# A change to a kernel

A Trainium2 kernel in raw Bass. Each change is traced through the code before it is run; then its result is given, and at the end why.

## The inputs

From the reference program:

~~~python
D_MODEL = 1024
BATCH = 1
SEQ = 1024
DEPTH = 2
CTX_LEN = 256
GRID_W = 64
HGRN_HEADS = 8
HGRN_HEAD_DIM = D_MODEL // HGRN_HEADS
CHUNK = 64
CONV_WIDTH = 3
FFN_HIDDEN = ((8 * D_MODEL + 3 * 256 - 1) // (3 * 256)) * 256
N_HGRN_LAYERS = (DEPTH + 1) // 2
N_CONV_LAYERS = DEPTH // 2
N_MOD = 6
EPS = 1e-6
F_FLOOR = 1e-6
kernel_name = "hybrid_hgrn2_shortconv_dit_trunk"
_drawn_inputs = setup_inputs
def setup_inputs(seed: int = 0) -> dict:
    key = jax.random.key(seed)
    ks = jax.random.split(key, 16)
    d = D_MODEL
    def nrm(k, shape, scale):
        return scale * jax.random.normal(k, shape, jnp.float32)
    return {
        "x": nrm(ks[0], (BATCH, SEQ, d), 1.0),
        "c": nrm(ks[1], (BATCH, d), 1.0),
        "ctx": nrm(ks[2], (BATCH, CTX_LEN, d), 1.0),
        "c_ctx": nrm(ks[3], (d,), 1.0),
        "ada_w": nrm(ks[4], (DEPTH, d, N_MOD * d), 0.5 * d ** -0.5),
        "ada_b": nrm(ks[5], (DEPTH, N_MOD * d), 0.01),
        "norm_w": 1.0 + nrm(ks[6], (DEPTH, 4, d), 0.05),
        "hgrn_w_in": nrm(ks[7], (N_HGRN_LAYERS, d, 5 * d), d ** -0.5),
        "hgrn_w_out": nrm(ks[8], (N_HGRN_LAYERS, d, d), d ** -0.5),
        "hgrn_gnorm": 1.0 + nrm(ks[9], (N_HGRN_LAYERS, HGRN_HEAD_DIM), 0.05),
        "hgrn_lb": 1.0 + nrm(ks[10], (N_HGRN_LAYERS, HGRN_HEADS * HGRN_HEAD_DIM), 0.5),
        "conv_w_in": nrm(ks[11], (N_CONV_LAYERS, d, 3 * d), d ** -0.5),
        "conv_w": nrm(ks[12], (N_CONV_LAYERS, CONV_WIDTH, d), CONV_WIDTH ** -0.5),
        "conv_w_out": nrm(ks[13], (N_CONV_LAYERS, d, d), d ** -0.5),
        "ffn_w_in": nrm(ks[14], (DEPTH, d, 2 * FFN_HIDDEN), d ** -0.5),
        "ffn_w_out": nrm(ks[15], (DEPTH, FFN_HIDDEN, d), FFN_HIDDEN ** -0.5),
    }
def setup_inputs(seed=0):
    import zlib
    import numpy as np
    out = dict(_drawn_inputs(seed))
    spreads = {}
    factors = {'ctx': 37.297, 'c_ctx': 26.881, 'hgrn_gnorm': 8.731}
    for name, (base, spread) in spreads.items():
        noise = np.random.default_rng([zlib.crc32(name.encode()), seed]).standard_normal(out[name].shape)
        drawn = base * np.exp(spread * noise) if base else spread * noise
        out[name] = __import__('jax').numpy.asarray(drawn.astype(out[name].dtype))
    for name, factor in factors.items():
        out[name] = (out[name] * factor).astype(out[name].dtype)
    return out
~~~

## The kernel

This version passes the check below. Parts that the changes do not touch are left out, as marked.

~~~python
from contextlib import ExitStack
import concourse.bass as bass
from concourse import mybir
F32 = mybir.dt.float32
F32R = mybir.dt.float32r
U8 = mybir.dt.uint8
ACT = mybir.ActivationFunctionType
ALU = mybir.AluOpType
P = 128
D = 1024
KB = D // P
SEQ, CTX = 1024, 256
HALF = 512
GRID_W = 64
HEADS = D // P
FFN = 2816
FFN_GROUPS = FFN // (2 * P)
LAT = SEQ // P
# ... lines 19 to 24 left out
FWD, BWD = 0, 1
# ... lines 26 to 29 left out
G_OUT = HEADS
G_CONV = G_OUT + 4
# ... lines 32 to 35 left out
N_HGRN_OUT = N_HEADS + HEADS * HEAD_PANELS
N_FFN0 = N_HGRN_OUT + KB
N_CONV = N_FFN0 + FFN_GROUPS * 6
N_CONV_OUT = N_CONV + KB * 3
N_FFN1 = N_CONV_OUT + KB
N_PANELS = N_FFN1 + FFN_GROUPS * 6
# ... lines 42 to 51 left out
NSQ = 2 * KB
BY_BLOCK = (0, 1, 5)
AFTER_FFN = (3, 7)
# ... lines 55 to 58 left out
def scan_readers(use):
# ... lines 60 to 69 left out
    if use < U_O:
        return [("state_b", STATE_OPS, STATE_AT[use - U_KVB] - 1)]
    if use < U_BC:
        return [("o_gated", 2, use - U_O)]
# ... lines 74 to 79 stand in the diff
    return t[i] if isinstance(i, int) else t[bass.ds(i, 1)].rearrange("o p n -> (o p) n")
def state_chunks(d):
    if d == FWD:
        return list(range(CHUNKS - 1))
    return list(range(CCH - 1, -1, -1)) + list(range(CHUNKS - 1, CCH, -1))
def build_trunk(nc, x, ctx, cond, ada, ada_bias, norm_w, lb_raw, gnorm, conv_w,
                w_hgrn_in, w_hgrn_out, w_conv_in, w_conv_out, w_ffn_in, w_ffn_out, out):
    base = (nc.sbuf_base + 31) // 32 * 32
    def at(name, kib, shape, dt=F32):
        return nc.alloc_sbuf_tensor_at(name, shape, dt, offset=base + int(kib * 1024))
    h_hi = at("h_hi", 0, [P, KB, SEQ], F32R)
    h_lo = at("h_lo", 32, [P, KB, SEQ], F32R)
    ada_first = at("ada_first", 0, [P, ADA_START, D])
    start_acc = at("start_acc", 184, [P, 2, ADA_START // ADA_GROUP, HALF])
    mix = at("mix", 64, [P, KB, SEQ])
    y = at("y", 64, [P, KB, SEQ])
    w_raw = at("w_raw", 96, [P, 2, D])
    w_hi = at("w_hi", 104, [P, 2, D], F32R)
    w_lo = at("w_lo", 112, [P, 2, D], F32R)
    ada_raw = at("ada_raw", 120, [P, 2, D])
# ... lines 100 to 103 left out
    scaled = at("scaled", 184, [P, 4, HALF])
    modulated = at("modulated", 192, [P, 4, HALF])
    squares = at("squares", 204, [P, 4, HALF])
# ... lines 107 to 138 left out
    def small(name, n):
        t = at(name, small_at[0], [P, n])
        small_at[0] += (4 * n + 31) // 32 * 32 / 1024
        return t
    ones = small("ones", 1)
    zero = small("zero", 1)
    cond_in = small("cond_in", 2 * KB)
    silu_cond = small("silu_cond", 2 * KB)
    bias = small("bias", 12 * KB)
    mods = small("mods", 12 * KB)
    cmods = small("cmods", 2 * KB)
    nw = small("nw", 8 * KB)
    lbr = small("lbr", KB)
    lb_exp = small("lb_exp", 3 * KB)
    lb = small("lb", KB)
    one_minus_lb = small("one_minus_lb", KB)
    gn = small("gn", 1)
    cw = small("cw", 3 * KB)
    in_scale = small("in_scale", 5 * KB)
    out_scale = small("out_scale", 4 * KB)
    var = small("var", KB)
    inv_var = small("inv_var", KB)
    rstd = small("rstd", KB)
# ... lines 162 to 167 stand in the diff
    ctx_mgr = ExitStack()
    with ctx_mgr:
        psum = ctx_mgr.enter_context(nc.psum_tensor("psum", [P, 8 * HALF], F32))
        names = """panel_loaded0 panel_loaded1 w_hi_done panel_split panel_started
            gemm_full gemm_evac ctx_full ctx_evac
# ... lines 173 to 179 stand in the diff
            gate_sig gs_ready o_squared o_gated o_sum_full ovar_done orstd_ready mix_ready mods_ready
            mix_hi mix_split
            hidden_done hidden_hi_done hidden_ready partial_full partial_evac y_zeroed
            conv_done""".split()
        S = {n: ctx_mgr.enter_context(nc.semaphore(n)) for n in names}
# ... lines 185 to 189 left out
        def bank(i, a=0, b=HALF):
            return psum[:, i * HALF + a:i * HALF + b]
# ... lines 192 to 194 left out
        sum_out = [bank(0 if norm in AFTER_FFN else 6, 0, KB) for norm in range(8)]
# ... lines 196 to 199 left out
        def chunk(t, c):
            return t[:, c * P:(c + 1) * P]
        def cols_of(half):
            return slice(half * HALF, (half + 1) * HALF)
# ... lines 204 to 207 left out
        def both(t, first, b):
            one = t[:, 0, first:first + P]
            width = t.shape[2]
            pattern = [list(one.ap[0]), [2 * b, P // (2 * b)], [width + b, 2], [1, b]]
            return bass.AP(tensor=one.tensor, offset=one.offset, ap=pattern)
        Q_HALF, K_HALF = (1, 0), (0, 1)
        def total_of(d, i):
            n = ALL >> i
# ... lines 216 to 221 stand in the diff
            def small_load(dst, src):
                sp.dma_start(dst, src).then_inc(S["small_loaded"], 16)
            def panel(n, slot, src):
                if not (isinstance(n, int) and n < 2):
                    sp.wait_ge(S["panel_split"], n - 1)
                sp.dma_start(w_raw[:, slot, :], src).then_inc(S[f"panel_loaded{slot}"], 16)
            def ada_panel(m, slot):
                if not (isinstance(m, int) and m < 2):
                    sp.wait_ge(S["ada_step"], m * 2 - 2)
                sp.dma_start(ada_raw[:, slot, :], pick(ada, m + ADA_START)).then_inc(S[f"ada_loaded{slot}"], 16)
# ... lines 232 to 287 left out
            with sp.Fori(0, KB // 2) as i:
                for e in range(2):
                    blk = i * 2 + e
                    for j in range(3):
                        panel(blk * 3 + (N_CONV + j), (e + j) % 2, pick(w_conv_in, blk * 3 + j))
                        for a in CONV_ADA[j]:
                            ada_panel(blk * ADA_GROUP + (ADA_GROUP * G_CONV + a), a % 2)
            stream(N_CONV_OUT, KB, w_conv_out)
            ffn_loads(N_FFN1, w_ffn_in[1], w_ffn_out[1])
            for half in range(2):
                for m in range(KB):
                    sp.wait_ge(S["x_updated"], updated(3, m, half))
# ... lines 300 to 302 left out
        def _(pool):
            pool.memset(ones[:, :], 1.0).then_inc(S["consts"], 1)
            pool.memset(zero[:, :], 0.0).then_inc(S["consts"], 1)
# ... lines 306 to 310 left out
            for n, (i, d) in enumerate((i, d) for i in range(LEVELS) for d in (FWD, BWD)):
# ... lines 312 to 314 left out
                                   pattern=[[-2 * b, P // (2 * b)], [0, b]], channel_multiplier=1
                                   ).then_inc(S["masks_f32"], 1)
                pool.wait_ge(S["masks_f32"], 2 * n + 1)
                pool.affine_select(out=m, in_=m, compare_op=ALU.is_ge, fill=0.0,
# ... lines 319 to 333 stand in the diff
                a, b = kb * P, (kb + 1) * P
                pe.matmul(out_ap, w_hi[:, slot, a:b], rhs_hi, start=first, stop=False)
                pe.matmul(out_ap, w_hi[:, slot, a:b], rhs_lo, start=False, stop=False)
                return pe.matmul(out_ap, w_lo[:, slot, a:b], rhs_hi, start=False, stop=last)
            def panel_begin(n):
                pe.wait_ge(S["panel_split"], n + 1)
            def gemm_blocks(n, o, slot, pair, operand_wait=None):
                for half in range(2):
                    dst = bank(2 * pair + half)
                    cols = slice(half * HALF, (half + 1) * HALF)
# ... lines 344 to 346 left out
                    for kb in range(KB):
                        if operand_wait is not None:
                            operand_wait(half, kb)
                        if half == 0 and kb == 0:
                            pe.matmul(dst, w_hi[:, slot, 0:P], h_hi[:, 0, cols], start=True,
                                      stop=False).then_inc(S["panel_started"], 1)
                            pe.matmul(dst, w_hi[:, slot, 0:P], h_lo[:, 0, cols], start=False, stop=False)
                            mm = pe.matmul(dst, w_lo[:, slot, 0:P], h_hi[:, 0, cols], start=False, stop=False)
                        else:
                            mm = products(dst, slot, kb, h_hi[:, kb, cols], h_lo[:, kb, cols],
# ... lines 357 to 360 left out
            def gemm_panel(n, o, slot, pair, operand_wait=None):
                for _ in gemm_blocks(n, o, slot, pair, operand_wait):
                    pass
            def pair_by_halves(n, o, operand_wait):
                for half in range(2):
                    for slot in range(2):
                        dst = bank(2 * half + slot)
                        if half == 0:
                            panel_begin(n + slot)
                        pe.wait_ge(S["gemm_evac"], o + 2 * half + slot + 1)
                        for kb in range(KB):
                            operand_wait(half, slot, kb)
                            rhs_hi, rhs_lo = h_hi[:, kb, cols_of(half)], h_lo[:, kb, cols_of(half)]
                            if kb == 0 and slot == half:
                                pe.matmul(dst, w_hi[:, slot, 0:P], rhs_hi, start=True,
                                          stop=False).then_inc(S["panel_started"], 1)
                                pe.matmul(dst, w_hi[:, slot, 0:P], rhs_lo, start=False, stop=False)
                                mm = pe.matmul(dst, w_lo[:, slot, 0:P], rhs_hi, start=False, stop=False)
# ... lines 379 to 395 stand in the diff
                for c in range(4 * half, 4 * half + 4):
                    mm = pe.matmul(bank(b, (c % 4) * P, (c % 4 + 1) * P), rstd[:, c:c + 1].broadcast_to([P, P]), ident[:, :],
                                   start=True, stop=True)
                mm.then_inc(S["bc_full"], 1)
            def ada_sums(g):
# ... lines 401 to 403 left out
                for j in range(ADA_GROUP):
                    mm = pe.matmul(ada_out[:, j:j + 1], ada_acc[:, j * P:(j + 1) * P], ones[:, :],
                                   start=True, stop=True)
                mm.then_inc(S["ada_summed"], 1)
            pe.sem_inc(S["scan_full"], SCAN_USES)
            pe.sem_inc(S["panel_started"], 1)
# ... lines 410 to 416 stand in the diff
                    for c in range(CCH):
                        mm = pe.matmul(csum_out[:, c:c + 1],
                                       chunk(squares[:, 2 * part + j // 2, :], (j % 2) * CCH + c), ones[:, :],
                                       start=(part == 0 and j == 0 and c == 0), stop=(part == 1 and j == 3),
                                       skip_group_check=True)
# ... lines 422 to 425 left out
            for c in range(CCH):
                mm = pe.matmul(bank(7, c * P, (c + 1) * P), crstd[:, c:c + 1].broadcast_to([P, P]),
                               ident[:, :], start=True, stop=True)
            mm.then_inc(S["cbc_full"], 1)
            for g in range(ADA_START // ADA_GROUP):
                for cond_of in range(2):
                    pe.wait_ge(S["start_step"], 16 * g + 15 + cond_of)
                    for j in range(ADA_GROUP):
                        c = 2 * (ADA_GROUP * g + j) + cond_of
                        mm = pe.matmul(ada_first_out[:, c:c + 1], start_acc[:, cond_of, g, j * P:(j + 1) * P],
                                       ones[:, :], start=True, stop=True)
            mm.then_inc(S["ada_first_done"], 1)
            pe.wait_ge(S["cscaled"], 1)
            def scan_use(hh, use):
                earlier = [u for u in range(use) if u % 2 == use % 2]
                if earlier:
                    for name, per_head, idx in scan_readers(earlier[-1]):
                        pe.wait_ge(S[name], hh * per_head + (credit[name] + idx + 1))
                else:
                    before = [u for u in range(SCAN_USES) if u % 2 == use % 2][-1]
                    for name, per_head, idx in scan_readers(before):
                        pe.wait_ge(S[name], hh * per_head + (credit[name] - per_head + idx + 1))
# ... lines 448 to 508 left out
            def head(gemm_of, parity, scan_of, first=False):
# ... lines 510 to 516 left out
                def steps():
# ... lines 518 to 520 left out
                    for i in range(HEAD_PANELS):
                        wait = (lambda half, kb: pe.wait_ge(S["h_ready"], KB * half + kb + 1)) if first and i == 0 else None
# ... lines 523 to 570 left out
            head(0, 0, None, first=True)
            with pe.Fori(0, HEADS // 2 - 1) as i:
                head(i * 2 + 1, 1, i * 2)
                head(i * 2 + 2, 0, i * 2 + 1)
            head(HEADS - 1, 1, HEADS - 2)
            head(None, 0, HEADS - 1)
# ... lines 577 to 624 stand in the diff
                        broadcast_rstd(norm, 1)
                return wait
            def ffn(f, n0, o0, wait, norm):
                def hidden_panels(n, o, first=0):
                    for j in range(first, FFN_HIDDEN_PANELS):
                        gemm_panel(n + j, o + 2 * j, j % 2, j % 2)
                def out_panels(n, grp, buf):
                    pe.wait_ge(S["hidden_ready"], grp * 4 + (4 * FFN_GROUPS * f + 4))
                    for j in range(FFN_OUT_PANELS):
                        panel_begin(n + j)
                        for m in range(4):
                            for half in range(2):
                                idx = j * 8 + m * 2 + half
                                cols = slice(half * HALF, (half + 1) * HALF)
                                dst = bank(4 + idx % 4)
                                pe.wait_ge(S["partial_evac"], grp * 16 + (16 * FFN_GROUPS * f + idx + 1))
                                for kb in range(2):
                                    a = (kb * 4 + m) * P
                                    mm = pe.matmul(dst, w_hi[:, j, a:a + P], hidden_hi[buf][:, kb, cols],
                                                   start=(kb == 0), stop=False)
                                    if m == 0 and half == 0 and kb == 0:
                                        mm.then_inc(S["panel_started"], 1)
                                    pe.matmul(dst, w_hi[:, j, a:a + P], hidden_lo[buf][:, kb, cols],
                                              start=False, stop=False)
                                    mm = pe.matmul(dst, w_lo[:, j, a:a + P], hidden_hi[buf][:, kb, cols],
                                                   start=False, stop=(kb == 1))
                                mm.then_inc(S["partial_full"], 1)
                def last_out_panels(n, grp, buf):
                    base_f = 16 * FFN_GROUPS * f + 16 * grp
                    pe.wait_ge(S["hidden_ready"], grp * 4 + (4 * FFN_GROUPS * f + 4))
                    for half in range(2):
                        cols = cols_of(half)
                        for j in range(FFN_OUT_PANELS):
                            if half == 0:
                                panel_begin(n + j)
                            for m in range(4):
                                idx = half * 8 + j * 4 + m
                                dst = bank(4 + idx % 4)
                                pe.wait_ge(S["partial_evac"], base_f + idx + 1)
                                for kb in range(2):
                                    a = (kb * 4 + m) * P
                                    mm = pe.matmul(dst, w_hi[:, j, a:a + P], hidden_hi[buf][:, kb, cols],
                                                   start=(kb == 0), stop=False)
                                    if m == 0 and half == j and kb == 0:
                                        mm.then_inc(S["panel_started"], 1)
                                    pe.matmul(dst, w_hi[:, j, a:a + P], hidden_lo[buf][:, kb, cols],
                                              start=False, stop=False)
# ... lines 672 to 683 stand in the diff
                with pe.Fori(0, (FFN_GROUPS - 1) // 2) as i:
                    for e in range(2):
                        hidden_panels(i * 12 + (n0 + 4 + 6 * e), i * 16 + (o0 + 8 + 8 * e))
                        out_panels(i * 12 + (n0 + 8 + 6 * e), i * 2 + e, e)
                last_out_panels(n0 + 6 * FFN_GROUPS - 2, FFN_GROUPS - 1, 0)
            out_projection(N_HGRN_OUT, O_HGRN_OUT, 1, 0, G_OUT)
            next_norm(2)
            ffn(0, N_FFN0, O_FFN0, start_wait(2, NSQ), 3)
            next_norm(4)
            def conv_block(blk, e, first=0):
                for j in range(first, 3):
                    gemm_panel(blk * 3 + (N_CONV + j), blk * 6 + (O_CONV + 2 * j), (e + j) % 2, (e + j) % 2)
                ada_sums(blk + G_CONV)
            pair_by_halves(N_CONV, O_CONV, start_wait(4, 2 * NSQ))
            conv_block(0, 0, 2)
            conv_block(1, 1)
            with pe.Fori(1, KB // 2) as i:
                conv_block(i * 2, 0)
                conv_block(i * 2 + 1, 1)
            out_projection(N_CONV_OUT, O_CONV_OUT, 5, NSQ)
            next_norm(6)
            ffn(1, N_FFN1, O_FFN1, start_wait(6, 3 * NSQ), 7)
        @block.scalar
        def _(act):
# ... lines 708 to 711 left out
            def square_step(norm, j, t):
                m, half = place(norm, j)
                if NSQ * norm + j >= 4:
                    act.wait_ge(S["squares_used"], NSQ * norm + j - 3)
                copy(squares[:, j % 4, :], t[:, m, cols_of(half)], "squares_ready", ACT.Square)
            def root(norm, half):
                c = slice(4 * half, 4 * half + 4)
                act.wait_ge(S["var_done"], 4 * norm + 2 * half + 2)
# ... lines 720 to 725 left out
            act.sem_inc(S["gemm_evac"], 4)
            act.sem_inc(S["ctx_evac"], 1)
            for name in ("scan_evac", "o_squared"):
                act.sem_inc(S[name], credit[name])
# ... lines 730 to 739 left out
            for part in range(2):
                act.wait_ge(S["squares_used"], NSQ - 2 + 2 * part)
# ... lines 742 to 747 left out
            def residual_square(norm, sub, j):
                m, half = place(norm, j)
                act.wait_ge(S["x_updated"], updated(sub, m, half))
# ... lines 751 to 756 left out
            def modulate(norm, inst, scale, shift):
                for half in range(2):
                    for m in range(KB):
                        n = NSQ * inst + KB * half + m
                        act.wait_ge(S["scaled_done"], n + 1)
# ... lines 762 to 881 left out
            act.wait_ge(S["scaled_done"], NSQ)
# ... lines 883 to 912 left out
            def ffn(f, o0, norm):
# ... lines 914 to 921 left out
                act.wait_ge(S["h_ready"], NSQ * (2 + 2 * f))
# ... lines 923 to 960 left out
            split_mix(NSQ, lambda m, half: act.wait_ge(S["conv_done"], 5 + 5 * m + 5), O_CONV_OUT)
# ... lines 962 to 967 left out
        def _(dve):
            V = nc.vector
            def tt(dst, a, b, op, sem):
                V.tensor_tensor(dst, a, b, op).then_inc(S[sem], 1)
            for name in ("scores_evac", "state_f", "state_b", "o_gated", "mix_ready"):
                dve.sem_inc(S[name], credit[name])
            dve.sem_inc(S["hidden_done"], 2)
            dve.sem_inc(S["partial_evac"], 4)
            dve.sem_inc(S["conv_done"], 5)
# ... lines 977 to 981 left out
            tt(e, lbr[:, :], one_layer, ALU.subtract, "params")
            dve.wait_ge(S["masks_f32"], 4 * LEVELS)
            V.tensor_copy(masks[:, :, :], mask_f32[:, :, :]).then_inc(S["gates_done"], 1)
            dve.wait_ge(S["params"], 3)
            V.reciprocal(inv, e).then_inc(S["params"], 1)
# ... lines 987 to 989 left out
            tt(lb[:, :], e, e, ALU.subtract, "params")
            dve.wait_ge(S["params"], 6)
            V.tensor_scalar(one_minus_lb[:, :], lb[:, :], -1.0, 1.0, ALU.mult, ALU.add).then_inc(S["params"], 1)
            dve.wait_ge(S["params"], 7)
# ... lines 994 to 1001 stand in the diff
                V.reciprocal(inv_var[:, c], var[:, c]).then_inc(S["var_done"], 1)
            def make_h(norm, inst):
                def low(half, m):
                    dve.wait_ge(S["h_hi_done"], NSQ * inst + KB * half + m + 1)
                    tt(h_lo[:, m, cols_of(half)], modulated[:, m % 4, :], h_hi[:, m, cols_of(half)],
                       ALU.subtract, "h_ready")
                for half in range(2):
                    dve.wait_ge(S["bc_full"], 2 * norm + half + 1)
                    for m in range(KB):
                        n = NSQ * inst + KB * half + m
                        if n >= 4:
                            dve.wait_ge(S["modulated_done"], n - 3)
                        tt(scaled[:, m % 4, :], xt[:, m, cols_of(half)], bank(bc(norm, half)), ALU.mult, "scaled_done")
                        if m >= 2:
                            low(half, m - 2)
                    low(half, KB - 2)
                    low(half, KB - 1)
                    if norm > 0 and half == 0:
# ... lines 1020 to 1025 stand in the diff
                    for m in range(KB + 1):
                        if m < KB:
                            tt(y[:, m, cols], y[:, m, cols], bank(bc(norm, half)), ALU.mult, "x_updated")
                        if m == 0:
                            continue
                        r = m - 1
                        dve.wait_ge(S["x_updated"], n0 + (2 * r + 1 if r == 0 else 2 * r))
                        V.scalar_tensor_tensor(xt[:, r, cols], y[:, r, cols],
                                               out_scale[:, sub * KB + r:sub * KB + r + 1],
                                               xt[:, r, cols], ALU.mult, ALU.add).then_inc(S["x_updated"], 1)
# ... lines 1036 to 1040 left out
            for g_first in range(ADA_START // ADA_GROUP):
                dve.wait_ge(S[f"ada_first{g_first}"], 16)
                for kb in range(KB):
                    src = ada_first[:, ADA_GROUP * g_first + kb // 2, (kb % 2) * HALF:(kb % 2 + 1) * HALF]
                    for cond_of in range(2):
                        acc = start_acc[:, cond_of, g_first, :]
                        weight = silu_cond[:, 2 * kb + cond_of:2 * kb + cond_of + 1]
                        if kb == 0:
                            V.tensor_scalar(acc, src, weight, None, ALU.mult).then_inc(S["start_step"], 1)
                        else:
                            dve.wait_ge(S["start_step"], 16 * g_first + 2 * kb + cond_of - 1)
                            V.scalar_tensor_tensor(acc, src, weight, acc, ALU.mult, ALU.add
# ... lines 1053 to 1057 left out
            V.tensor_scalar(cvar[:, 0:CCH], csum_out, 1.0 / D, EPS, ALU.mult, ALU.add).then_inc(S["cvar_done"], 1)
            dve.wait_ge(S["cvar_done"], 1)
            V.reciprocal(cvar[:, CCH:2 * CCH], cvar[:, 0:CCH]).then_inc(S["cvar_done"], 1)
# ... lines 1061 to 1068 left out
            def weigh(dst, scale, weights, sem):
                V.scalar_tensor_tensor(dst, scale, 1.0, weights, ALU.add, ALU.mult).then_inc(S[sem], 1)
# ... lines 1071 to 1075 left out
            def ada_rows(g, a):
                dve.wait_ge(S[f"ada_loaded{a % 2}"], g * 32 + 16 * (a // 2 + 1))
                for t in range(2):
# ... lines 1079 to 1081 left out
                    if kb == 0:
                        dve.wait_ge(S["ada_summed"], g + 1)
                        V.tensor_scalar(ada_acc[:, :], src, weight, None, ALU.mult).then_inc(S["ada_step"], 1)
                    else:
                        dve.wait_ge(S["ada_step"], g * 8 + kb)
                        V.scalar_tensor_tensor(ada_acc[:, :], src, weight, ada_acc[:, :],
                                               ALU.mult, ALU.add).then_inc(S["ada_step"], 1)
# ... lines 1089 to 1092 left out
            def head(gemm_of, scan_of):
# ... lines 1094 to 1097 left out
                def q_and_totals(d):
                    V.tensor_tensor(qd[d][:, :], q[:, :], lat(gates[d]), ALU.mult).then_inc(scan_sem[d], 1)
                def decay_level(i):
                    b = 1 << i
                    tot = [total_of(d, i).rearrange("p (n two) -> p n two", two=2) for d in (FWD, BWD)]
                    for part in range(2):
# ... lines 1104 to 1106 left out
                        for d in (FWD, BWD):
                            if part == 0:
                                dve.wait_ge(scan_sem[d], hs * SCAN_STEPS + (1 + 5 * i))
                            n0, n1 = k0 // (2 * b), k1 // (2 * b)
                            kk = halves(k[d][:, k0:k1], b)[:, :, K_HALF[d], :]
                            V.tensor_tensor(kk, kk, tot[d][:, n0:n1, 1 - K_HALF[d]:2 - K_HALF[d]].broadcast_to(
                                [P, n1 - n0, b]), ALU.mult).then_inc(scan_sem[d], 1)
                            if d == BWD:
                                dve.wait_ge(S["scores_evac"], hs * SCORE_EVACS + (SCORE_EVACS + 2 * i + part + 1))
                            n0, n1 = (CTX + q0) // (2 * b), (CTX + q1) // (2 * b)
                            qq = halves(qd[d][:, q0:q1], b)[:, :, Q_HALF[d], :]
                            V.tensor_tensor(qq, qq, tot[d][:, n0:n1, 1 - Q_HALF[d]:2 - Q_HALF[d]].broadcast_to(
                                [P, n1 - n0, b]), ALU.mult).then_inc(scan_sem[d], 1)
# ... lines 1120 to 1126 left out
                def states(d, part):
                    order = state_chunks(d)
                    for j in range(4 * part, min(4 * part + 4, CHUNKS - 1)):
# ... lines 1130 to 1132 left out
                        step = -1 if d == BWD else 1
                        first = 0 if d == FWD else LAT - 1
                        def place(s):
                            return state[d][:, first + step * (1 if s == 1 else s - 2), :]
                        if j == 0:
                            dve.wait_ge(scan_sem[d], hs * SCAN_STEPS + SCAN_STEPS)
                            V.tensor_copy(place(1), src).then_inc(state_sem[d], 1)
                        else:
                            dve.wait_ge(state_sem[d], hs * STATE_OPS + (STATE_OPS + j))
                            c = order[j]
                            V.scalar_tensor_tensor(place(j + 1), place(j), total_of(d, LEVELS)[:, c:c + 1], src,
                                                   ALU.mult, ALU.add).then_inc(state_sem[d], 1)
                if hs is not None:
                    lbs, oml = lb[:, bass.ds(hs, 1)], one_minus_lb[:, bass.ds(hs, 1)]
                    base_g = hs * 6 + 1
                    for d in (FWD, BWD):
# ... lines 1149 to 1152 left out
                        V.tensor_scalar(k[d][:, :], k[d][:, :], oml, None, ALU.mult).then_inc(S["gates_done"], 1)
# ... lines 1154 to 1188 left out
                    V.reciprocal(ovar[:, LAT:2 * LAT], ovar[:, 0:LAT]).then_inc(S["ovar_done"], 1)
# ... lines 1190 to 1210 left out
            def split_mix(inst):
                for half in range(2):
                    for m in range(KB):
                        dve.wait_ge(S["mix_hi"], NSQ * inst + KB * half + m + 1)
                        tt(h_lo[:, m, cols_of(half)], mix[:, m, cols_of(half)], h_hi[:, m, cols_of(half)],
                           ALU.subtract, "mix_split")
            def ffn(f):
                V.memset(y[:, :, :], 0.0).then_inc(S["y_zeroed"], 1)
# ... lines 1219 to 1230 left out
                def add_last_partials(norm):
                    g0 = 16 * FFN_GROUPS * f + 16 * (FFN_GROUPS - 1)
                    dve.wait_ge(S["partial_evac"], g0 + 4)
                    for idx in range(NSQ):
                        m, half = idx % KB, idx // KB
                        dve.wait_ge(S["partial_full"], g0 + idx + 1)
                        tt(y[:, m, cols_of(half)], y[:, m, cols_of(half)], bank(4 + idx % 4), ALU.add,
                           "partial_evac")
                        if idx == KB + 3:
                            variance(norm, 0)
                def add_partials(grp):
                    g0 = 16 * FFN_GROUPS * f
                    dve.wait_ge(S["partial_evac"], grp * 16 + (g0 + 4))
                    for m in range(KB):
                        for half in range(2):
                            idx = 2 * m + half
                            dst = y[:, m, half * HALF:(half + 1) * HALF]
                            dve.wait_ge(S["partial_full"], grp * 16 + (g0 + idx + 1))
                            tt(dst, dst, bank(4 + idx % 4), ALU.add, "partial_evac")
                def hidden_group(grp, o, buf, first=False):
                    for kb in range(2):
                        hidden_block(grp * 2 + kb, o + 4 * kb, buf, kb, first and kb == 0)
                o0 = (O_FFN0, O_FFN1)[f]
                hidden_group(0, o0, 0, first=True)
                dve.wait_ge(S["y_zeroed"], f + 1)
                with dve.Fori(0, (FFN_GROUPS - 1) // 2) as i:
                    for e in range(2):
                        hidden_group(i * 2 + (e + 1), i * 16 + (o0 + 8 + 8 * e), 1 - e)
                        add_partials(i * 2 + e)
                add_last_partials(AFTER_FFN[f])
            split_mix(0)
# ... lines 1262 to 1268 stand in the diff
            dve.wait_ge(S["x_reloaded"], 16)
            dve.wait_ge(S["mods_ready"], 4)
            add_residual(1, 0)
            make_h(2, 1)
# ... lines 1273 to 1275 left out
            def conv_block(blk):
# ... lines 1277 to 1282 left out
                for a in range(ADA_GROUP):
                    ada_rows(blk + G_CONV, a)
# ... lines 1285 to 1288 left out
                V.tensor_scalar(conv_v[:, :], conv_u[:, :], tap(1), None, ALU.mult).then_inc(S["conv_done"], 1)
                dve.wait_ge(S["conv_done"], c0 + 2)
                V.scalar_tensor_tensor(v[:, :, 1:], u[:, :, :GRID_W - 1], tap(0), v[:, :, 1:],
                                       ALU.mult, ALU.add).then_inc(S["conv_done"], 1)
                dve.wait_ge(S["conv_done"], c0 + 3)
                V.scalar_tensor_tensor(v[:, :, :GRID_W - 1], u[:, :, 1:], tap(2), v[:, :, :GRID_W - 1],
                                       ALU.mult, ALU.add).then_inc(S["conv_done"], 1)
# ... lines 1296 to 1298 left out
                ada_bias_add(blk + G_CONV)
            with dve.Fori(0, KB) as i:
                conv_block(i)
            dve.wait_ge(S["ada_evac"], G_CONV + KB)
            tt(out_scale[:, 2 * KB:3 * KB], mods[:, 8 * KB:9 * KB], nw[:, 5 * KB:6 * KB], ALU.mult, "mods_ready")
# ... lines 1304 to 1309 stand in the diff
            make_h(6, 3)
            ffn(1)
            add_residual(7, 3)
def kernel(x, c, ctx, c_ctx, ada_w, ada_b, norm_w, hgrn_w_in, hgrn_w_out, hgrn_gnorm, hgrn_lb,
# ... lines 1314 to 1319 left out
        kb, m = w.shape[0] // P, w.shape[1] // parts // P
# ... lines 1321 to 1327 left out
    arrays["ada"] = np.concatenate([w.reshape(ADA_GROUP, 2, P, -1, HALF).transpose(3, 0, 2, 1, 4).reshape(-1, P, D)
# ... lines 1329 to 1334 left out
    arrays["w_hgrn_in"] = panels(a(hgrn_w_in)[0], 5)[:, list(HEAD_PARTS)].reshape(-1, P, D)
# ... lines 1336 to 1349 left out
~~~

## The check

Each version is built for the chip and then run in the instruction-level simulator with its race detector on. The run must end, and the outputs must be finite and agree with the reference within bounds. A version can fail by a data race, a semaphore race, a deadlock, NaN or inf, wrong values, a read of memory that it has not written, or a refusal by the build. The simulator fills memory that was never written with NaN and refuses most reads of bytes that still belong to an earlier tile.

## Change 1, to the kernel above

~~~diff
--- before.py
+++ after.py
@@ -74,6 +74,8 @@
     return [("mix_ready", 2, use - U_BC)]
 def updated(sub, m, half):
     return 2 * KB * (2 * sub + half) + min(2 * m + 3, 2 * KB)
+def added(norm, half):
+    return NSQ * norm + (NSQ - 1 + half if norm in BY_BLOCK else KB * (half + 1))
 def place(norm, j):
     return (j // 2, j % 2) if norm in BY_BLOCK else (j % KB, j // KB)
 def pick(t, i):
@@ -162,6 +164,7 @@
     cvar = small("cvar", 2 * CCH)
     crstd = small("crstd", CCH)
     ada_acc = small("ada_acc", HALF)
+    square_acc = [at("square_acc0", 212, [P, HALF]), small("square_acc1", HALF)]
     ovar = small("ovar", 2 * LAT)
     orstd = small("orstd", LAT)
     assert base + (small_at[0]) * 1024 <= nc.sbuf_usable_end
@@ -173,7 +176,7 @@
             ada_first0 ada_first1 ada_first2 ada_first3 start_step ada_loaded0 ada_loaded1 ada_step ada_first_done ada_summed ada_evac
             small_loaded x_loaded ctx_loaded x_reloaded stored
             masks_f32 consts silu_done cmod_done params
-            squares_ready squares_used var_done rstd_ready bc_full scaled_done x_updated
+            squares_ready squares_used summed var_done rstd_ready bc_full scaled_done x_updated
             modulated_done h_hi_done h_ready
             csq_ready csq_used cvar_done crstd_ready cbc_full cscaled cmodulated chi_done hc_ready
             sigmoids gates_done diag_ready scan_f scan_b k_merged scan_full scan_evac scores_evac state_f state_b
@@ -216,6 +219,18 @@
             if i == 0:
                 return gates[d][:, :]
             return (totals[d] if i % 2 else totals_even[d])[:, 0:n]
+        def add_squares(ops, engine, norm, j):
+            m, half = place(norm, j)
+            acc = square_acc[half][:, :]
+            n = NSQ * norm + j
+            if m == 0:
+                engine.wait_ge(S["squares_ready"], n + 1)
+                ops.tensor_tensor(acc, squares[:, j % 4, :], zero[:, 0:1].broadcast_to([P, HALF]), ALU.add
+                                  ).then_inc(S["squares_used"], 1)
+            else:
+                engine.wait_ge(S["squares_ready"], n + 1)
+                engine.wait_ge(S["squares_used"], n)
+                ops.tensor_tensor(acc, acc, squares[:, j % 4, :], ALU.add).then_inc(S["squares_used"], 1)
         block = ctx_mgr.enter_context(nc.Block())
         @block.sync
         def _(sp):
@@ -319,15 +334,34 @@
                                    base=b * K_HALF[d] + b - 1,
                                    pattern=[[2 * b, P // (2 * b)], [0, b]], channel_multiplier=-1
                                    ).then_inc(S["masks_f32"], 1)
-            with pool.Fori(0, N_PANELS // 2) as i:
-                for slot in range(2):
-                    pool.wait_ge(S[f"panel_loaded{slot}"], i * 16 + 16)
-                    pool.wait_ge(S["panel_started"], i * 2 + slot + 1)
-                    pool.tensor_tensor(w_hi[:, slot, :], w_raw[:, slot, :],
-                                       zero[:, 0:1].broadcast_to([P, D]), ALU.add).then_inc(S["w_hi_done"], 1)
-                    pool.wait_ge(S["w_hi_done"], i * 2 + slot + 1)
-                    pool.tensor_tensor(w_lo[:, slot, :], w_raw[:, slot, :], w_hi[:, slot, :],
-                                       ALU.subtract).then_inc(S["panel_split"], 1)
+            def split(n, slot):
+                pool.wait_ge(S[f"panel_loaded{slot}"], (n - slot) * 8 + 16)
+                pool.wait_ge(S["panel_started"], n + 1)
+                pool.tensor_tensor(w_hi[:, slot, :], w_raw[:, slot, :],
+                                   zero[:, 0:1].broadcast_to([P, D]), ALU.add).then_inc(S["w_hi_done"], 1)
+                pool.wait_ge(S["w_hi_done"], n + 1)
+                pool.tensor_tensor(w_lo[:, slot, :], w_raw[:, slot, :], w_hi[:, slot, :],
+                                   ALU.subtract).then_inc(S["panel_split"], 1)
+            def splits(n0, n1):
+                with pool.Fori(n0 // 2, n1 // 2) as i:
+                    for slot in range(2):
+                        split(i * 2 + slot, slot)
+            def norm_squares(norm):
+                for j in range(NSQ):
+                    add_squares(pool, pool, norm, j)
+            def first_panels(n, norm):
+                split(n, 0)
+                norm_squares(norm)
+                split(n + 1, 1)
+            splits(0, N_FFN0)
+            first_panels(N_FFN0, 2)
+            splits(N_FFN0 + 2, N_CONV)
+            norm_squares(3)
+            first_panels(N_CONV, 4)
+            splits(N_CONV + 2, N_FFN1)
+            first_panels(N_FFN1, 6)
+            splits(N_FFN1 + 2, N_PANELS)
+            norm_squares(7)
         @block.tensor
         def _(pe):
             def products(out_ap, slot, kb, rhs_hi, rhs_lo, first, last):
@@ -379,17 +413,22 @@
                             else:
                                 mm = products(dst, slot, kb, rhs_hi, rhs_lo, kb == 0, kb == KB - 1)
                         mm.then_inc(S["gemm_full"], 1)
-            def square_sums(norm, j):
-                m, half = place(norm, j)
-                if j == (NSQ - 1 if norm in BY_BLOCK[1:] else KB) and norm > 0:
+            def start_sums(j):
+                m, half = place(0, j)
+                pe.wait_ge(S["squares_ready"], j + 1)
+                for c in range(4):
+                    mm = pe.matmul(sum_out[0][:, 4 * half + c:4 * half + c + 1],
+                                   chunk(squares[:, j % 4, :], c), ones[:, :],
+                                   start=(j == 0 and c == 0), stop=(m == KB - 1), skip_group_check=True)
+                mm.then_inc(S["squares_used"], 1)
+            def norm_sums(norm, half):
+                pe.wait_ge(S["squares_used"], added(norm, half))
+                if half == 1:
                     pe.wait_ge(S["var_done"], 4 * norm + 1)
-                pe.wait_ge(S["squares_ready"], NSQ * norm + j + 1)
-                first = j == 0 or (j == KB and norm not in BY_BLOCK)
                 for c in range(4):
                     mm = pe.matmul(sum_out[norm][:, 4 * half + c:4 * half + c + 1],
-                                   chunk(squares[:, j % 4, :], c), ones[:, :],
-                                   start=(first and c == 0), stop=(m == KB - 1), skip_group_check=True)
-                mm.then_inc(S["squares_used"], 1)
+                                   chunk(square_acc[half], c), ones[:, :], start=True, stop=True)
+                mm.then_inc(S["summed"], 1)
             def broadcast_rstd(norm, half):
                 pe.wait_ge(S["rstd_ready"], 2 * norm + half + 1)
                 b = bc(norm, half)
@@ -410,7 +449,7 @@
             pe.sem_inc(S["ada_summed"], 1)
             pe.wait_ge(S["consts"], 5)
             for j in range(NSQ):
-                square_sums(0, j)
+                start_sums(j)
             for part in range(2):
                 pe.wait_ge(S["csq_ready"], part + 1)
                 for j in range(4):
@@ -577,48 +616,31 @@
             def out_projection(n0, o0, norm, split_before, group=None):
                 pair_by_halves(n0, o0, lambda half, slot, kb: pe.wait_ge(
                     S["mix_split"], split_before + KB * half + kb + 1))
-                square_sums(norm, 0)
-                square_sums(norm, 1)
                 if group is not None:
                     ada_sums(group)
                 with pe.Fori(1, KB // 2 - 1) as i:
                     gemm_panel(i * 2 + n0, i * 4 + o0, 0, 0)
-                    sums_in_loop(norm, i * 4 - 2, 2)
                     gemm_panel(i * 2 + (n0 + 1), i * 4 + (o0 + 2), 1, 1)
-                    sums_in_loop(norm, i * 4, 0)
                     if group is not None:
                         ada_sums(i + group)
                 n, o = n0 + KB - 2, o0 + 2 * KB - 4
                 gemm_panel(n, o, 0, 0)
-                square_sums(norm, NSQ - 6)
-                square_sums(norm, NSQ - 5)
                 if group is not None:
                     ada_sums(group + 3)
                 for step, _ in enumerate(gemm_blocks(n + 1, o + 2, 1, 1)):
-                    if step in (3, 4):
-                        square_sums(norm, NSQ - 7 + step)
                     if step == KB + 3:
-                        square_sums(norm, NSQ - 2)
+                        norm_sums(norm, 0)
                     if step == KB + 6:
                         broadcast_rstd(norm, 0)
-                square_sums(norm, NSQ - 1)
+                norm_sums(norm, 1)
                 broadcast_rstd(norm, 1)
-            def sums_in_loop(norm, j, slot):
-                for half in range(2):
-                    pe.wait_ge(S["squares_ready"], j + (NSQ * norm + half + 1))
-                    for c in range(4):
-                        mm = pe.matmul(sum_out[norm][:, 4 * half + c:4 * half + c + 1],
-                                       chunk(squares[:, slot + half, :], c), ones[:, :],
-                                       start=False, stop=False, skip_group_check=True)
-                    mm.then_inc(S["squares_used"], 1)
             def next_norm(norm):
-                for j in range(KB):
-                    square_sums(norm, j)
+                norm_sums(norm, 0)
                 broadcast_rstd(norm, 0)
             def start_wait(norm, before):
                 def wait(half, slot, kb):
-                    if half == 0 and slot == 0:
-                        square_sums(norm, KB + kb)
+                    if half == 0 and slot == 0 and kb == 4:
+                        norm_sums(norm, 1)
                     if slot == 0:
                         pe.wait_ge(S["h_ready"], before + KB * half + kb + 1)
                     if half == 0 and slot == 1 and kb == 3:
@@ -672,12 +694,10 @@
                                     mm = pe.matmul(dst, w_lo[:, j, a:a + P], hidden_hi[buf][:, kb, cols],
                                                    start=False, stop=(kb == 1))
                                 mm.then_inc(S["partial_full"], 1)
-                                if half == 1 and j == 0:
-                                    square_sums(norm, 2 * m)
-                                    square_sums(norm, 2 * m + 1)
+                                if idx == KB + 3:
+                                    norm_sums(norm, 0)
                     broadcast_rstd(norm, 0)
-                    for j in range(KB, NSQ):
-                        square_sums(norm, j)
+                    norm_sums(norm, 1)
                     broadcast_rstd(norm, 1)
                 pair_by_halves(n0, o0, wait)
                 hidden_panels(n0, o0, 2)
@@ -994,8 +1014,10 @@
             dve.wait_ge(S["gates_done"], 1)
             def variance(norm, half):
                 c = slice(4 * half, 4 * half + 4)
-                last = NSQ - 1 + half if norm in BY_BLOCK else KB * (half + 1)
-                dve.wait_ge(S["squares_used"], NSQ * norm + (last if norm > 0 else NSQ))
+                if norm == 0:
+                    dve.wait_ge(S["squares_used"], NSQ)
+                else:
+                    dve.wait_ge(S["summed"], 2 * (norm - 1) + half + 1)
                 V.tensor_scalar(var[:, c], sum_out[norm][:, c], 1.0 / D, EPS, ALU.mult, ALU.add
                                 ).then_inc(S["var_done"], 1)
                 dve.wait_ge(S["var_done"], 4 * norm + 2 * half + 1)
@@ -1020,6 +1042,8 @@
                         variance(norm, 1)
             def add_residual(norm, sub):
                 for half in range(2):
+                    if norm in BY_BLOCK and half == 0:
+                        add_squares(V, dve, norm, NSQ - 1)
                     dve.wait_ge(S["bc_full"], 2 * norm + half + 1)
                     n0 = 2 * KB * (2 * sub + half)
                     cols = cols_of(half)
@@ -1262,7 +1286,12 @@
             for group in range(G_OUT, G_CONV):
                 for a in range(ADA_GROUP):
                     ada_rows(group, a)
+                if group < G_CONV - 1:
+                    for j in range(4 * (group - G_OUT), 4 * (group - G_OUT) + 4):
+                        add_squares(V, dve, 1, j)
                 ada_bias_add(group)
+            for j in range(NSQ - 4, NSQ - 1):
+                add_squares(V, dve, 1, j)
             dve.wait_ge(S["ada_evac"], G_CONV)
             weigh(in_scale[:, 2 * KB:3 * KB], mods[:, 7 * KB:8 * KB], nw[:, 4 * KB:5 * KB], "mods_ready")
             variance(1, 0)
@@ -1304,6 +1333,8 @@
             weigh(in_scale[:, 3 * KB:4 * KB], mods[:, 10 * KB:11 * KB], nw[:, 6 * KB:7 * KB], "mods_ready")
             tt(out_scale[:, 3 * KB:4 * KB], mods[:, 11 * KB:12 * KB], nw[:, 7 * KB:8 * KB], ALU.mult, "mods_ready")
             split_mix(1)
+            for j in range(NSQ - 1):
+                add_squares(V, dve, 5, j)
             variance(5, 0)
             dve.wait_ge(S["mods_ready"], 7)
             add_residual(5, 2)
~~~

### Trace

1. The diff, in order.
- New `added(norm, half)`: a threshold on `squares_used`.
- `square_acc`: `square_acc0` at 212 KiB (2 KiB), `square_acc1` in the small area (2 KiB).
- New semaphore `summed`.
- `add_squares`: reads `squares[:, j % 4, :]` and accumulates into `square_acc[half]`, incrementing `squares_used`.
- Pool: the panel loop is cut into ranges, with norms 2, 3, 4, 6 and 7 accumulated between them.
- PE: `square_sums` becomes `start_sums` (norm 0) and `norm_sums` (banks 6 or 0).
- Out projection, `start_wait` and `last_out_panels`: per-square matmuls replaced by two `norm_sums`.
- DVE: `variance` waits `summed`; norms 1 and 5 are accumulated there, their last square inside `add_residual`.

2. Space. `squares` runs 204 KiB + 4·512·4 B = 8 KiB, to 212, so `square_acc0` is adjacent without touching it. What else lies at 212, and where `small_at` starts, is in left-out lines 107 to 138. The printed smalls add to 4192 B, and 6240 B with `square_acc1`; the start is unprinted, so the total cannot be formed. Nothing printed shows an overlap.

3. Panel split. Is every panel still split once, in order? FFN_GROUPS is 2816 / 256 = 11, so each FFN has 66 panels. All printed increments from N_HGRN_OUT on are even (8, 66, 24, 8, 66), and 40 head panels are even if HEAD_PANELS is 5. The old loop covered `N_PANELS // 2` pairs, and the PE consumed all panels, so N_PANELS is even; with even increments after them, N_FFN0, N_CONV and N_FFN1 are even too. The load wait is `(n - slot) * 8 + 16`; for n = 2i + slot that is 16i + 16, as before. `panel_started` n + 1 also agrees.

4. Does Pool accumulating before `split(n + 1, 1)` close a cycle for norm 2? `split(N_FFN0, 0)` needs panel N_FFN0 - 1 started, which happened in the out projection. Then 16 squares are consumed. PE at half 0, slot 0 needs only panel n of the panels, and its `norm_sums(norm, 1)` at kb = 4 needs only squares and `var_done`. Panel n + 1 is needed at slot 1. Its split needs panel n started, which comes at `kb == 0 and slot == half`, before kb = 4. No cycle; norms 4 and 6 have the same shape.

5. Norm 3 and norm 7. Pool first splits N_CONV - 1, which needs panel N_CONV - 2 started: `half == j` with j = 0 fires at once in `last_out_panels`. So Pool reaches `norm_squares(3)`. PE increments `partial_full` for idx 11, then waits `squares_used` 48 + 8. DVE adds partials 0 to 11 and only then calls `variance(3, 0)`, so the eight half-0 values of `y` already exist for Act. Act's square 4 waits 49, which Pool supplies. PE's next wait, idx 12, is `partial_evac` base + 13, covered by 4 + 12 adds. This drains.

6. Norm 1 on DVE. Squares per group: 0..3, 4..7, 8..11, then 12..14 after the last bias add. Act's square 4 waits 17, provided by square 0. Squares 4..7 need out panels 2 and 3, which PE runs before `ada_sums(1 + group)`. Can DVE's wait starve the ada stream? `ada_rows` of group g + 1 already waits `ada_summed` for group g, and PE gives that after panels 2g and 2g + 1. The new wait concerns the same panels plus Act's evacuation, so SP sees no new kind of order. Last group: `ada_sums(group + 3)` comes after panel 6, whose banks need only panel 4 evacuated. Act's squares 8..11 wait at most 24, met by square 7. Square 12 waits 25, given in the third group.

7. The final panel: PE at step KB + 3 waits `added(1, 0)` = 31, meaning j = 0..14. Square 14 is block 7, half 0, whose product finished earlier. DVE then gets `summed` 1 for `variance(1, 0)`. `norm_sums(1, 1)` waits 32, given by `add_squares(V, dve, norm, 15)` at the head of `add_residual`, before DVE waits `bc_full`. Square 15 needs used 28, already reached. No cycle.

8. Norm 5. DVE finishes `split_mix(1)`, then adds 0..14. Act needs `squares_used` above 80 only from square 4 on, belonging to panel 2, which follows the whole pair and hence all of `split_mix(1)`. The old PE order imposed that as well. `variance(5, 0)` waits summed 2·4 + 1 = 9; four norms give 8, so the ninth is `norm_sums(5, 0)`. Correct.

9. Accumulator reuse. The m = 0 add carries no wait on `squares_used`. Could Pool overwrite `square_acc[0]` for norm 2 while PE still reads norm 1? Norm 2's square 0 needs `x_updated` of half 0, which follows `bc_full`, issued by PE after `norm_sums(1, 0)` completed into variance and rstd. Half 1 follows `bc_full` of half 1 likewise. Norm 3 comes after a whole FFN; 3 to 4 and 5 to 6 repeat the argument. Other adds wait `squares_used` n, which means that every earlier add has completed, so the same-engine read after write is covered as the Trainium skill demands of DVE.

10. Does `squares_used` mix incrementers? DVE's 32nd increment precedes, on a strict FIFO engine, the `x_updated` work that enables Pool's 33rd; between them stand `x_updated` waits. Act's square at norm 2 waits on that, then raises `squares_ready`, on which Pool waits. Norm 0's sixteen from PE precede norm 1. PE's wait for 32 cannot be met by another engine's increment in place of DVE's.

11. PSUM. `norm_sums` uses `start=True, stop=True` per column. The skill's PSUM page says that `first_mm` clears bits over the bank, not data, so earlier single-shot columns keep their values. Half 1 waits `var_done` 4·norm + 1, the completion of DVE's read of half 0, so no DVE read overlaps PE. For norm 2, `norm_sums(2, 0)` follows in PE order `broadcast_rstd(1, 1)`, which needed `variance(1, 1)` finished. Bank 6 or 0 is written no earlier than the old code did.

12. Operands. Pool touches SBUF only. DVE's two SBUF inputs start in partition 0. `zero` is filled before `consts` reaches 5, and PE waits that before the chain leading to norm 1, so the read is ordered. `chunk(square_acc[half], c)` is [P, P] F32, as the earlier squares were. Column sums over the added tile equal the old accumulated sums apart from rounding order.

13. Is half 1's sum late for `make_h`? `variance(2, 1)` runs at the end of DVE's half 0. PE reaches kb = 4 with h_ready for kb 0..3 only, and the squares of half 1 are Act's, of the `xt` that `add_residual` wrote before `make_h`. The broadcast at slot 1, kb 3 still follows.

14. No fault was found. The riskiest new access is Pool's unwaited m = 0 write of `square_acc`, closed by `dve.wait_ge(S["bc_full"], 2 * norm + half + 1)`. What remains open is the occupant of 212 KiB and the small area's end, which are unprinted. The forecast is a pass.

Verdict before the run: it passes the check (chance of passing: 80 in 100).

### Result

The version passed the check.

## Why change 1 passed

A near version failed with a data race:

~~~text
PsumBankConflict: PSUM bank conflict (core 0): DVE READ(psum) and the earlier PE WRITE(psum) both use PSUM bank 6, partitions 0-31, and nothing orders them: the earlier instruction is PE instruction #64 and engine DVE is only synchronized with PE instructions through #48.
Prior Instruction I-1418 :  PE Matmult out=[dt.float32@psum_set+3079:[[4096, 128], [1, 1]]] in=[dt.float32@ones_102_set:[[1, 128], [1, 1]], dt.float32@squares_65_set+1920:[[2048, 128], [1, 128]]] start_tensor_calc=False stop_tensor_calc=True tile_size=(128, 128) tile_position=(0, 0)  update:S[squares_used]++1
[cut]
~~~

From that version to this one:

~~~diff
--- before.py
+++ after.py
@@ -347,19 +347,20 @@
                     for slot in range(2):
                         split(i * 2 + slot, slot)
-            def norms_before(n, norms):
+            def norm_squares(norm):
+                for j in range(NSQ):
+                    add_squares(pool, pool, norm, j)
+            def first_panels(n, norm):
                 split(n, 0)
-                for norm in norms:
-                    for j in range(NSQ):
-                        add_squares(pool, pool, norm, j)
+                norm_squares(norm)
                 split(n + 1, 1)
             splits(0, N_FFN0)
-            norms_before(N_FFN0, (2,))
+            first_panels(N_FFN0, 2)
             splits(N_FFN0 + 2, N_CONV)
-            norms_before(N_CONV, (3, 4))
+            norm_squares(3)
+            first_panels(N_CONV, 4)
             splits(N_CONV + 2, N_FFN1)
-            norms_before(N_FFN1, (6,))
+            first_panels(N_FFN1, 6)
             splits(N_FFN1 + 2, N_PANELS)
-            for j in range(NSQ):
-                add_squares(pool, pool, 7, j)
+            norm_squares(7)
         @block.tensor
         def _(pe):
@@ -450,5 +451,4 @@
             for j in range(NSQ):
                 start_sums(j)
-            pe.sem_inc(S["summed"], 2)
             for part in range(2):
                 pe.wait_ge(S["csq_ready"], part + 1)
@@ -1015,5 +1015,8 @@
             def variance(norm, half):
                 c = slice(4 * half, 4 * half + 4)
-                dve.wait_ge(S["summed"], 2 * norm + (half + 1 if norm > 0 else 2))
+                if norm == 0:
+                    dve.wait_ge(S["squares_used"], NSQ)
+                else:
+                    dve.wait_ge(S["summed"], 2 * (norm - 1) + half + 1)
                 V.tensor_scalar(var[:, c], sum_out[norm][:, c], 1.0 / D, EPS, ALU.mult, ALU.add
                                 ).then_inc(S["var_done"], 1)
~~~

The easiest place to break was the hand-over of norm 0's sums from PE to DVE. DVE reads bank 6 in `variance(0, ...)`, and this version makes it wait on `S["squares_used"], NSQ`. `start_sums` attaches each increment to the last of its four matmuls, and there are 16 calls, so 16 means that all 64 matmuls have completed.

The near version waited for 2 on `summed`, raised by a standalone `pe.sem_inc(S["summed"], 2)` after the loop. The message names the pair: a DVE read of bank 6 against PE instruction #64, with DVE synchronized only through #48. I-1418 writes offset 3079 = 6·512 + 7 from `squares` offset 1920 = 3·512 + 384, which is j = 15, chunk 3, the last matmul. Its own update is `squares_used`, which that wait did not use.

The deciding rule is on the PSUM page of the Trainium skill: an increment by a trailing sequencer instruction, which by itself waits only until the earlier matmuls are dispatched, is not a completion signal, and it belongs on the producing matmul or on a drain. The message agrees.

The near version's Pool order for norm 3 also looks like a cycle: `split(N_CONV, 0)` needs panel N_CONV − 1 started, which PE does only after `norm_sums(3, 0)`. The message shown does not report it, so this rests on reading alone. This version puts `norm_squares(3)` ahead of that split.

On a chip. No chip run of this version is shown, and a pass in the simulator leaves that open.

The trace in hindsight. The forecast was right. Step 5 decided the Pool order, showing that Pool reaches norm 3's squares with only panel N_CONV − 2 started. No step's reasoning is false, but the summary in step 1 that `variance` waits `summed` leaves out norm 0, which waits `squares_used`. The trace missed the near fault's place: step 11 treats only `norm_sums`, and step 10 says only that norm 0's sixteen increments precede norm 1. The wait under `if norm == 0`, which keeps the old threshold of 16 on `squares_used` and orders DVE's read of bank 6 after `start_sums`, is never closed. Step 2 left the occupant of 212 KiB and the end of the small area open because their lines are left out; the pass settles both for the checker.

To carry over. When a change moves a DVE wait on PSUM sums to another semaphore, check that the matmuls themselves or a drain behind them carry its increments, since a standalone `sem_inc` on PE does not by itself show that earlier matmuls have completed.
